# A change to a kernel

A Trainium2 kernel in Tile. Each change is traced through the code before it is run; then its result is given, and at the end why.

## The inputs

From the reference program:

~~~python
D_MODEL = 1024
BATCH = 1
SEQ = 512
DEPTH = 2
GRID_W = 64
CTX_LEN = 256
D_MIX = D_MODEL
HEAD_DIM = 64
D_ATT = D_MIX // 4
D_RWKV = D_MIX // 4
D_POOL = D_MIX // 4
D_FOUR = D_MIX - D_ATT - D_RWKV - D_POOL
N_Q_HEADS = D_ATT // HEAD_DIM
N_KV_HEADS = 2
D_KV = N_KV_HEADS * HEAD_DIM
N_RWKV_HEADS = D_RWKV // HEAD_DIM
POOL_WINDOWS = (2, 4, 8, 16)
N_POOL_GROUPS = 4
POOL_GROUP = D_POOL // N_POOL_GROUPS
N_FOUR_GROUPS = 4
FOUR_GROUP = D_FOUR // N_FOUR_GROUPS
DECAY_RANK = 32
ICL_RANK = 32
GATE_RANK = 64
D_FF = 2816
Q_BLOCK = 128
ROPE_THETA = 10000.0
LN_EPS = 1e-5
QK_EPS = 1e-6
GN_EPS = 64e-5
N_SUB = 3
DEEPNORM_ALPHA = (2 * DEPTH) ** 0.25
DEEPNORM_BETA = (8 * DEPTH) ** -0.25
SPLIT_SIZES = (D_ATT, D_KV, D_KV, D_RWKV, D_RWKV, D_RWKV, D_RWKV, D_POOL, D_FOUR)
D_IN = D_ATT + 2 * D_KV + 4 * D_RWKV + D_POOL + D_FOUR
kernel_name = "hybrid_headgroup_dit_block"
F32 = jnp.float32
~~~

The reference program's inputs, by name, type and shape:

~~~text
x: float32 [1, 512, 1024]
c: float32 [1, 1024]
ctx: float32 [1, 256, 1024]
c_ctx: float32 [1024]
w_mod: float32 [2, 1024, 9216]
b_mod: float32 [2, 9216]
ln_g: float32 [2, 3, 1024]
ln_b: float32 [2, 3, 1024]
w_ffn_in: float32 [2, 2, 1024, 5632]
w_ffn_out: float32 [2, 2, 2816, 1024]
w_in: float32 [2, 1024, 2048]
q_norm_g: float32 [2, 64]
k_norm_g: float32 [2, 64]
rwkv_mu: float32 [2, 6, 256]
decay_w0: float32 [2, 2, 256]
decay_w1: float32 [2, 2, 256, 32]
decay_w2: float32 [2, 2, 32, 256]
icl_a0: float32 [2, 2, 256]
icl_a1: float32 [2, 2, 256, 32]
icl_a2: float32 [2, 2, 32, 256]
gate_g1: float32 [2, 256, 64]
gate_g2: float32 [2, 64, 256]
k_k: float32 [2, 256]
k_a: float32 [2, 256]
r_k: float32 [2, 4, 64]
gn_g: float32 [2, 256]
gn_b: float32 [2, 256]
pool_w: float32 [2, 4, 64, 64]
pool_scale: float32 [2, 256]
fourier_w: float32 [2, 256, 256]
w_out: float32 [2, 1024, 1024]
~~~

## The kernel

This version passes the check below. Parts that the changes do not touch are left out, as marked.

~~~python
import math
from contextlib import ExitStack
import numpy as np
import concourse.bass as bass
import concourse.tile as tile
from concourse import mybir
from concourse.masks import make_identity
F32 = mybir.dt.float32
F32R = mybir.dt.float32r
BF16 = mybir.dt.bfloat16
AF = mybir.ActivationFunctionType
ALU = mybir.AluOpType
AX = mybir.AxisListType
PSUM = bass.MemoryType.PSUM
DRAM = bass.MemoryType.DRAM
D = 1024
SEQ = 512
CTX = 256
DEPTH = 2
# ... lines 20 to 22 left out
ALPHA = (2 * DEPTH) ** 0.25
# ... lines 24 to 27 left out
NTOK = {"L": SEQ, "C": CTX}
TILES = {"L": (0, 1, 2, 3), "C": (4, 5)}
TOK0 = {"L": CTX, "C": 0}
GRID_W = 64
MID = (5, 7)
BUFS = {"q": 33, "f": 4, "w": 8, "raw": 4}
class K:
    def __init__(self, ctx, tc, A):
        self.tc, self.nc, self.A = tc, tc.nc, A
        self.ctx = ctx
        self.const = ctx.enter_context(tc.tile_pool(name="const", bufs=1))
        self.sb = ctx.enter_context(tc.tile_pool(name="sb", bufs=1))
        self.small = ctx.enter_context(tc.tile_pool(name="small", bufs=1))
        self.dram = ctx.enter_context(tc.tile_pool(name="dram", bufs=1, space=DRAM))
# ... lines 42 to 44 left out
        self.gate = {}
        self.res = {}
        nc = self.nc
        self.ident = self.const.tile([128, 128], F32, name="ident")
# ... lines 49 to 54 left out
        self.half = self.const.tile([128, 1], F32, name="half")
        nc.vector.memset(self.half[:], 0.5)
    def nm(self, base):
        self.uid += 1
        return f"{base}_{self.uid}"
    def slot(self, shape, dt=F32, name="q", tag="q"):
        return self.sb.tile(shape, dt, tag=tag, name=self.nm(name), bufs=BUFS[tag])
    def sm(self, shape, name, bufs=2, dt=F32):
        return self.small.tile(shape, dt, tag=name, name=self.nm(name), bufs=bufs)
    def ps(self, shape, name="ps", tag="ps"):
        return self.psum.tile(shape, F32, tag=tag, name=self.nm(name), bufs=self.psum_bufs[tag])
# ... lines 66 to 71 left out
    def unit(self, src):
        nc = self.nc
        raw = self.slot([128, 1024], name="raw", tag="raw")
        nc.sync.dma_start(raw[:], src)
        hi = self.slot([128, 1024], F32R, "whi", "w")
        lo = self.slot([128, 1024], F32R, "wlo", "w")
        nc.scalar.copy(hi[:], raw[:])
        nc.vector.tensor_tensor(lo[:], raw[:], hi[:].bitcast(F32), op=ALU.subtract)
        return hi, lo
    def split(self, hi, lo, src):
        self.nc.scalar.copy(hi, src)
        self.nc.vector.tensor_tensor(lo, src, hi.bitcast(F32), op=ALU.subtract)
    def mm3(self, out, st, mv, start, stop):
        nc = self.nc
        nc.tensor.matmul(out, st[0], mv[0], start=start, stop=False)
        nc.tensor.matmul(out, st[0], mv[1], start=False, stop=False)
        nc.tensor.matmul(out, st[1], mv[0], start=False, stop=stop)
# ... lines 89 to 96 left out
    def first_load(self):
# ... lines 98 to 121 left out
        for s in range(2):
            t = self.scrow["LC"[s]] = self.slot([128, 1024], name="scrow")
            for half in range(2):
                p = self.ps([128, 512], "srp")
                for k in range(4):
                    kk = half * 4 + k
# ... lines 128 to 136 left out
        self.load_x("C")
    def first_cols(self, k, s):
# ... lines 139 to 147 left out
        elif s == "L":
# ... lines 149 to 152 left out
            row = self.slot([2, 256], name="rfirst", tag="f")
            nc.scalar.copy(row[:], p[0:2, 0:256])
            for x in range(2):
                nc.tensor.transpose(p[:, 256 + 2 * x:258 + 2 * x], row[:, x * 128:(x + 1) * 128], self.ident[0:2, 0:2])
            nc.vector.tensor_tensor(c[:, :, :, k], p[:, 256:260].rearrange("p (x s) -> p x s", x=2),
                                    b[:, :, k, None].to_broadcast([128, 2, 2]), op=ALU.add)
    def mod_alloc(self, l, sub, streams="LC"):
        nc = self.nc
        b = self.sm([128, 24], "bmod", bufs=3)
        nc.sync.dma_start(b[:], self.A["b_mod"][l, :, sub * 24:(sub + 1) * 24])
        for s in streams:
            self.mod[l, sub, s] = self.sm([128, 24], f"mod{s}", bufs=3)
        self.mod[l, sub, "b"] = b
    def mod_chunk(self, l, sub, i, streams="LC"):
# ... lines 167 to 174 left out
    def mod_tasks(self, l, sub, plan):
        return [(lambda i=i: self.mod_chunk(l, sub, i, [s for s in plan if i < plan[s]]))
                for i in range(max(plan.values()))]
    def mod_finish(self, l, sub, s, n=24, a=0):
        m = self.mod[l, sub, s]
        self.nc.vector.tensor_tensor(m[:, a:n], m[:, a:n], self.mod[l, sub, "b"][:, a:n], op=ALU.add)
    def make_gate(self, l, sub, s, factor):
        nc = self.nc
        m = self.mod[l, sub, s]
        g = self.slot([128, 1024], name="gate")
        for half in range(2):
            p = self.ps([128, 512], "gps")
            for k in range(4):
                kk = half * 4 + k
                nc.tensor.matmul(p[:, k * 128:(k + 1) * 128],
                                 m[:, 16 + kk:17 + kk].to_broadcast([128, 128]), self.ident[:],
                                 start=True, stop=True)
            nc.scalar.mul(g[:, half * 512:(half + 1) * 512], p[:], factor)
        self.gate[s] = g
    def affine_cols(self, l, sub, s, ln):
        nc = self.nc
        m = self.mod[l, sub, s]
        gp = self.sm([128, 8], f"gp{s}", bufs=2)
        bp = self.sm([128, 8], f"bp{s}", bufs=2)
        nc.vector.tensor_scalar(gp[:], m[:, 8:16], 1.0, None, op0=ALU.add)
        if ln is None:
            nc.vector.tensor_copy(bp[:], m[:, 0:8])
        else:
            gc = self.sm([128, 2, 8], "lncol", bufs=2)
            nc.sync.dma_start(gc[:], self.A["ln_cols"][ln[0], ln[1]])
            nc.vector.tensor_tensor(bp[:], gp[:], gc[:, 1], op=ALU.mult)
            nc.vector.tensor_tensor(bp[:], bp[:], m[:, 0:8], op=ALU.add)
            nc.vector.tensor_tensor(gp[:], gp[:], gc[:, 0], op=ALU.mult)
        return gp, bp
    def load_x(self, s):
        for i, t in enumerate(TILES[s]):
            self.res[t] = self.slot([128, 1024], name="res")
            self.nc.sync.dma_start(self.res[t][:], self.A["x" if s == "L" else "ctx"][i * 128:(i + 1) * 128, :])
    def to_h(self, s, gp, bp, before=None):
        nc = self.nc
        n = NTOK[s]
        per = 1024 // n
        h = {}
        for k in range(8):
            if k % per == 0:
                hi = self.slot([128, per, n], F32R, f"hhi{s}")
                lo = self.slot([128, per, n], F32R, f"hlo{s}")
# ... lines 222 to 224 left out
            for i, t in enumerate(TILES[s]):
                nc.tensor.transpose(p[:, i * 128:(i + 1) * 128], self.res[t][:, k * 128:(k + 1) * 128], self.ident[:])
            nc.scalar.activation(hi[:, k % per], p[:], AF.Identity, scale=gp[:, k:k + 1], bias=bp[:, k:k + 1])
# ... lines 228 to 232 left out
            eng = nc.gpsimd if k % 2 else nc.vector
            eng.tensor_tensor(lo[:, k % per], h32[:], hi[:, k % per].bitcast(F32), op=ALU.subtract)
            h[k] = (hi[:, k % per], lo[:, k % per])
        return h
    def layer_norm(self, t):
        nc = self.nc
        r = self.res[t]
        st = self.sm([128, 2, 6], "bnst", bufs=3)
        mv = self.sm([128, 2], "bnmv", bufs=3)
        rs = self.sm([128, 1], "rstd", bufs=3)
        for i in range(2):
            nc.vector.bn_stats(st[:, i], r[:, i * 512:(i + 1) * 512])
# ... lines 245 to 249 left out
    def rows(self, ln, factor):
        nc = self.nc
        out = []
        for i in range(2):
            t = self.slot([128, 1024], name="abrow")
            nc.sync.dma_start(t[:], self.A["ln_rows"][ln[0], ln[1], i:i + 1].to_broadcast([128, 1024]))
            if factor != 1.0:
                nc.scalar.mul(t[:], t[:], factor)
            out.append(t)
        return out
    def scale_res(self, t, ab):
        nc = self.nc
        r = self.res[t]
        nc.gpsimd.tensor_tensor(r[:], r[:], ab[0][:], op=ALU.mult)
        nc.gpsimd.tensor_tensor(r[:], r[:], ab[1][:], op=ALU.add)
# ... lines 265 to 268 left out
    def unspill(self, t):
        d = self.res[t]
        r = self.slot([128, 1024], name="res")
        self.nc.sync.dma_start(r[:], d[:])
        self.res[t] = r
    def evac(self, p, t, s, dh):
        nc = self.nc
        y = self.slot([128, 512], name="y", tag="f")
        sl = slice(dh * 512, (dh + 1) * 512)
        nc.vector.tensor_tensor(y[:], p[:], self.gate[s][:, sl], op=ALU.mult)
        nc.vector.tensor_tensor(self.res[t][:, sl], self.res[t][:, sl], y[:], op=ALU.add)
# ... lines 280 to 282 left out
    def g1(self, ws, fs, s, h, act, mixed=False, mid=None):
        if mixed:
            parts = [self.g1_out(f, s, act) for f in fs]
            todo = [(a, i, k) for k in range(8) for a in range(len(fs)) for i in range(2)]
        else:
            parts = []
            todo = [(a, i, k) for a in range(len(fs)) for i in range(2) for k in range(8)]
# ... lines 290 to 298 left out
    def g1_out(self, f, s, act):
        n = NTOK[s]
        if s == "L":
            pg, pu = self.ps([128, n], "pg")[:], self.ps([128, n], "pu")[:]
            a = self.slot([128, 2, n], F32R, "actL")
            act[s, f] = (a[:, 0], a[:, 1])
        else:
            p = self.ps([128, 2, n], "pgu")
            pg, pu = p[:, 0], p[:, 1]
# ... lines 308 to 318 left out
    def g2_half(self, l, j, fs, dh, act, streams):
# ... lines 320 to 322 left out
                p[t] = self.ps([128, 512], "py")
        for f in fs:
            if f % 2 == 0:
                u = [x[:].rearrange("p (f d) -> p f d", f=2) for x in self.unit(self.A["w_ffn_out"][l, j, f // 2, dh])]
            for s in streams:
                for i, t in enumerate(TILES[s]):
                    hi, lo = act[s, f]
# ... lines 330 to 335 left out
    def g2_last(self, l, j, fs, act, streams, done):
# ... lines 337 to 341 left out
        for s in streams:
            for i, t in enumerate(TILES[s]):
                c = slice(i * 128, (i + 1) * 128)
                for dh in range(2):
                    p = self.ps([128, 512], "py")
                    for f in fs:
                        hi, lo = act[s, f]
# ... lines 349 to 353 left out
    def ffn(self, l, j, streams, to_h, done, bg=(), pre=None, w01=None):
# ... lines 355 to 380 left out
    def mixer_params(self, l):
        nc, A = self.nc, self.A
        P = {}
# ... lines 384 to 419 left out
        col = P["cols"]
# ... lines 421 to 429 left out
        for fc in range(2):
            src = P["lora1"][:, fc, 0:128].rearrange("p (d t r) -> p d t r", d=2, t=2)
# ... lines 432 to 437 left out
        for fc in range(2):
# ... lines 439 to 441 left out
        for fc in range(2):
# ... lines 443 to 457 left out
    def w_in_qkv(self, l, h, to_h, streams, last):
        nc = self.nc
        us = [[x[:].rearrange("p (k c) -> p k c", k=2) for x in self.unit(self.A["w_qkv"][l, kp])] for kp in range(4)]
        z = {}
        h["L"] = to_h("L")
        for s in streams:
            c0 = 256 if (last and s == "C") else 0
            for i, t in enumerate(TILES[s]):
# ... lines 466 to 470 left out
                for k in range(8):
                    u = us[k // 2]
                    hi, lo = h[s][k]
# ... lines 474 to 482 left out
    def rwkv_in(self, l, h, P, streams, emit):
        nc = self.nc
        e = P["e"]
        R = {}
# ... lines 487 to 492 left out
            def f(s, p):
                n = NTOK[s]
                z, su = R[s, "zu"], R[s, "su"]
                nc.scalar.copy(z[:, fc], p[:])
                nc.vector.tensor_tensor(su[:, fc, 1:n - 1], z[:, fc, 0:n - 2], z[:, fc, 2:n], op=ALU.add)
                nc.vector.tensor_copy(su[:, fc, 0:n:n - 1], z[:, fc, 1:n - 1:n - 3])
            return f
        def sink_mix(name, mi, fc):
            def f(s, p):
                n = NTOK[s]
                o = R[s, name]
                b = self.slot([128, n], name="mixb", tag="f")
                nc.scalar.mul(o[:, fc], p[:], e[:, fc, mi:mi + 1])
                nc.scalar.mul(b[:], p[:], e[:, fc, 6 + mi:7 + mi])
                nc.vector.tensor_tensor(o[:, fc, 1:], o[:, fc, 1:], b[:, :n - 1], op=ALU.add)
                nc.vector.tensor_tensor(o[:, fc, :n - 1], o[:, fc, :n - 1], b[:, 1:], op=ALU.add)
            return f
        for fc in range(2):
            self.w_in_fm(l, 10 + fc, h, streams, sink_u(fc))
        self.lora1(P, R, streams)
        for fc in range(2):
            self.w_in_fm(l, 6 + fc, h, streams, sink_mix("k", 1, fc))
        for fc in range(2):
            self.w_in_fm(l, 8 + fc, h, streams, sink_mix("v", 2, fc))
        self.knorm(P, R, streams)
        for fc in range(2):
            self.w_in_fm(l, 4 + fc, h, [s for s in streams if s in emit], sink_mix("r", 0, fc))
        return R
    def lora1(self, P, R, streams):
# ... lines 522 to 524 left out
        G = Ah[0:64]
# ... lines 526 to 550 left out
    def knorm(self, P, R, streams):
        nc = self.nc
        col = P["cols"]
        nk = self.sm([128, 2, 1], "nkk")
        nc.vector.tensor_scalar(nk[:], col[:, :, 6:7], math.sqrt(0.5), None, op0=ALU.mult)
        for s in streams:
            n = NTOK[s]
            nt = n // 128
# ... lines 559 to 566 left out
            rs = self.sm([128, nt, 4], f"krs{s}")
# ... lines 568 to 575 left out
            for fc in range(2):
                pb = self.ps([128, n], "pkb", "rk")
                nc.tensor.matmul(pb[:], self.chselT[:, fc * 128:(fc + 1) * 128], rT, start=True, stop=True)
                nc.vector.scalar_tensor_tensor(R[s, "kk"][:, fc], k[:, fc], nk[:, fc], pb[:], op0=ALU.mult, op1=ALU.mult)
    def group_decay(self, P, R, s, d, o, emit, first):
# ... lines 581 to 586 left out
        E, En = gb[:, 0], gb[:, 1]
# ... lines 588 to 595 left out
        for fc in range(2):
# ... lines 597 to 604 left out
        for fc in range(2):
# ... lines 606 to 608 left out
        for fc in range(2):
            nc.scalar.activation(ta[:, fc], p[:, fc], AF.Tanh, scale=0.5, bias=e[:, fc, 14 + d:15 + d])
        for fc in range(2):
            nc.scalar.activation(kf[:, fc], ta[:, fc], AF.Identity, scale=e[:, fc, 12:13], bias=e[:, fc, 13:14])
        kd = kf
        kds = R[s, "kds"][:, :, o:o + 256] if emit else None
        if emit and (s, o) not in first:
# ... lines 616 to 619 left out
        return dict(E=E, En=En, ta=ta, kd=kd, pc=pc, kds=late)
    def group_start(self, P, R, s, off, emit, first):
        nc = self.nc
        G = {"s": s, "off": off, "emit": emit}
# ... lines 624 to 629 left out
    def group_pair(self, R, G, cp):
        nc = self.nc
        s, off, emit = G["s"], G["off"], G["emit"]
        nx = 2 if emit else 1
        AR = self.slot([128, 2, 2, 2, 2, 64], name="AR")
        BK = self.slot([128, 2, 2, 2, 2, 64], name="BK", tag="w")
        A = self.slot([128, 32, 32], name="NTX", tag="w")
        NT = A[64:96]
        ch = slice(128 * cp, 128 * cp + 128)
        cq = "p f (c q) -> p f c q"
        mul = lambda o, a, b: nc.vector.tensor_tensor(o, a, b, op=ALU.mult)
        H = {"G": G, "cp": cp, "gram": [], "A": A, "AR": AR}
        for d in range(2):
            D = G["D"][d]
# ... lines 644 to 647 left out
            E, En = [D[n][:, :, ch].rearrange(cq, c=2) for n in ("E", "En")]
            o = off[d]
            kk = nat(R[s, "kk"], o)
# ... lines 651 to 663 left out
            for fc in range(2):
                for c in range(2):
                    for hh in range(2):
                        q = slice(64 * hh, 64 * hh + 64)
# ... lines 668 to 670 left out
            for hh in range(2):
                nc.vector.tensor_tensor(gr[:, 4 * hh:4 * hh + 4, 0:64 * nx], p[hh][:].rearrange("p f c q -> p (f c) q")[:, :, 0:64 * nx],
                                        self.cmask[:, d, None, 0:64 * nx].to_broadcast([128, 4, 64 * nx]), op=ALU.mult)
            for b in range(2):
                q = slice(32 * b, 32 * b + 32)
                nc.scalar.mul(NT[:, :, 16 * b + 8 * d:16 * b + 8 * d + 8].rearrange("p t u -> p u t"), gr[q, :, 32 * b:32 * b + 32], -1.0)
            H["gram"].append(gr)
        T = self.slot([128, 2, 2, 256], name="bkT")
        UV = self.slot([128, 2, 2, 256], name="uv")
        for d in range(2):
            p = self.ps([128, 2, 256], "pbk", "rk")
            for c in range(2):
                for fc in range(2):
                    nc.tensor.transpose(p[:, c, fc * 128:(fc + 1) * 128], BK[:, d, fc, c].rearrange("p x q -> p (x q)"), self.ident[:])
            nc.scalar.copy(T[:, d], p[:])
        p = self.ps([128, 2, 256], "pv", "rk")
        for d in range(2):
            v = R[s, "v"][:, :, off[0] + 128 * cp:off[0] + 128 * cp + 128] if d == 0 else G["vr"][:, :, ch]
            for fc in range(2):
                nc.tensor.transpose(p[:, d, fc * 128:(fc + 1) * 128], v[:, fc], self.ident[:])
        for c in range(2):
            nc.scalar.copy(UV[64:128, :, c], p[64 * c:64 * c + 64])
        H["T"], H["UV"] = T, UV
        if cp:
            for D in G["D"]:
                if D["kds"] is not None:
                    nc.gpsimd.tensor_tensor(D["kds"], D["kds"], D["kd"], op=ALU.add)
        return H
    def group_solve(self, H):
        nc = self.nc
        A = H["A"]
        X1T, XT, NT = A[0:32], A[32:64], A[64:96]
        fl = "p a b -> p (a b)"
        def w(shape, name):
            return self.slot(shape, name=name, tag="w")
        M = w([128, 32, 32], "M")
        nc.vector.transpose(M[0:32].rearrange(fl), NT.rearrange(fl))
        nc.scalar.copy(M[32:64], M[0:32])
        nc.gpsimd.tensor_copy(M[64:96], M[0:32])
        nc.vector.transpose(M[96:128].rearrange(fl), NT.rearrange(fl))
        XS = w([128, 1024], "Xs")
        X, tmp, Pm = XS[:, 0:256].rearrange("p (t i) -> p t i", i=32), XS[:, 256:512], XS[0:32, 512:1024].rearrange("p (u t) -> p u t", t=32)
# ... lines 713 to 724 stand in the diff
        Xb = M[0:32].rearrange("p (x t) u -> p x t u", x=4)
        for x in range(4):
            nc.vector.transpose(Xb[:, x].rearrange(fl), X[32 * x:32 * x + 32].rearrange(fl))
        nc.vector.transpose(X1T.rearrange(fl), XT.rearrange(fl))
        p = self.ps([32, 16, 32], "pm1", "sv")
        for u in range(16):
            nc.tensor.matmul(p[:, u], H["gram"][u // 8][0:32, u % 8, 32:64], X1T[:, :, u], start=True, stop=True)
        nc.scalar.mul(Pm, p[:], -1.0)
        for d in range(2):
            gr = H["gram"][d]
            nc.gpsimd.memset(gr[32:64, :, 0:32], 0.0)
            for b in range(2):
                us = slice(16 * b + 8 * d, 16 * b + 8 * d + 8)
                for x in range(4):
                    eng = nc.gpsimd.tensor_copy if x % 2 else nc.scalar.copy
                    eng(gr[32 * b:32 * b + 32, :, 32 * b + x:32 * b + 32:4], Xb[:, x, :, us].rearrange("p t u -> p u t"))
        p = self.ps([32, 16, 32], "pm2", "sv")
        for u in range(16):
            nc.tensor.matmul(p[:, u].rearrange("p (t x) -> p x t", x=4), Pm[:, u], Xb[:, :, :, 16 + u], start=True, stop=True)
        for d in range(2):
            nc.scalar.copy(H["gram"][d][0:32, :, 32:64], p[:, 8 * d:8 * d + 8])
    def chain(self, R, H, final):
        nc = self.nc
        G, cp = H["G"], H["cp"]
        s, off, emit = G["s"], G["off"], G["emit"]
        nx = 2 if emit else 1
        m = 64 * nx
        for cc in range(2):
            c = 2 * cp + cc
            for d in range(2):
                for fc in range(2):
                    S = self.S[d, fc]
                    AR, T, UV = H["AR"][:, d, fc, cc], H["T"][:, d, cc], H["UV"][:, d, cc]
                    gr = H["gram"][d]
                    PC = G["PC"][d][:, fc, c:c + 1]
                    fsl = slice(fc * 128, fc * 128 + 128)
                    hd = [(slice(fc * 128 + 64 * x, fc * 128 + 64 * x + 64), slice(64 * x, 64 * x + 64), 4 * x + 2 * fc + cc)
                          for x in range(2)]
                    bank = self.ps([128, 3, 128], "pch", "ch")
# ... lines 764 to 767 left out
                    Wz = self.sm([64, 128], "Wz", bufs=4)
                    nc.scalar.copy(Wz[:], z[0:64])
                    if emit:
# ... lines 771 to 775 left out
                    if emit:
                        for fh, h, u in hd:
                            nc.tensor.matmul(z[64:128, h], gr[0:64, u, 64:128], UV[0:64, fh], start=False, stop=(h.start == 64))
                    if not (final and c == 3):
                        SP = self.sm([128, 128], "SP", bufs=4)
                        nc.scalar.mul(SP[:], S, PC)
                        nc.tensor.matmul(pS, T[:, fsl], UV[:, fsl], start=True, stop=True)
                        for fh, h, u in hd:
                            nc.vector.scalar_tensor_tensor(S[h, h], pS[h, h], PC[h], SP[h, h], op0=ALU.mult, op1=ALU.add)
                    if emit:
                        a = off[d] // 64 + (c if d == 0 else 3 - c)
                        Y = R[s, "Y"][64 * (a % 2):64 * (a % 2) + 64, a // 2, fsl]
                        if (s, a, fc) in self.ywritten:
                            nc.vector.tensor_tensor(Y, Y, z[64:128], op=ALU.add)
# ... lines 790 to 807 stand in the diff
        nc.vector.tensor_tensor(dl, st[:, :, 1], st[:, :, 4], op=ALU.subtract)
        nc.vector.tensor_tensor(dl, dl, dl, op=ALU.mult)
        nc.vector.tensor_tensor(var, st[:, :, 2], st[:, :, 5], op=ALU.add)
        nc.vector.tensor_scalar(var, var, 1.0 / 64, GN_EPS, op0=ALU.mult, op1=ALU.add)
# ... lines 812 to 834 stand in the diff
        t1 = self.slot([128, 1024], name="kTqC")
        t2 = self.slot([128, 1024], name="vqC")
        kT, V = t1[:, 0:768], t2[:, 0:768].rearrange("p (t e) -> p t e", t=6)
        F["k"] = kT
        qt = self.slot([128, 2, SEQ], name="qT")
        qT = {"L": [qt[:, 0], qt[:, 1]], "C": [t1[:, 768:1024], t2[:, 768:1024]]}
        for s in streams:
            qon = not (last and s == "C")
            if qon:
                F["q", s] = qT[s]
            for i, t in enumerate(TILES[s]):
# ... lines 846 to 850 left out
                ss = self.sm([128, 6], "qss")
                nc.vector.tensor_reduce(ss[:, 0:nh], sq[:, 0, 0:nh], axis=AX.X, op=ALU.add)
                nc.vector.tensor_scalar(ss[:, 0:nh], ss[:, 0:nh], 1.0 / 64, QK_EPS, op0=ALU.mult, op1=ALU.add)
                nc.gpsimd.tensor_tensor(ss[:, 0:nh], ss[:, 0:nh], self.neghalf[:, 0:nh], op=ALU.pow)
                nc.vector.tensor_tensor(zh, zh, ss[:, 0:nh, None].to_broadcast([128, nh, 64]), op=ALU.mult)
                if qon:
                    zq = zz[:, 0:256].rearrange("p (h e) -> p h e", e=64)
                    nc.vector.tensor_tensor(zq, zq, P["qkg"][:, None, 0:64].to_broadcast([128, 4, 64]), op=ALU.mult)
                zk = zz[:, 256:384].rearrange("p (h e) -> p h e", e=64)
                nc.vector.tensor_tensor(zk, zk, P["qkg"][:, None, 64:128].to_broadcast([128, 2, 64]), op=ALU.mult)
                src = zh
                if s == "L":
                    c2 = self.crope[:, 0, i, None, :].to_broadcast([128, 6, 64])
                    s2 = self.crope[:, 1, i, None, :].to_broadcast([128, 6, 64])
# ... lines 865 to 869 left out
                    src = ro
                p = self.ps([128, 3, 128], "pqT", "ch")
                nc_ = 3 if qon else 1
                for c in range(nc_):
                    nc.tensor.transpose(p[:, c], src[:, 2 * c:2 * c + 2].rearrange("p h e -> p (h e)"), self.ident[:])
                if qon:
                    for x in range(2):
                        nc.scalar.copy(F["q", s][x][:, i * 128:(i + 1) * 128], p[:, x])
                nc.scalar.copy(kT[:, TOK0[s] + i * 128:TOK0[s] + (i + 1) * 128], p[:, nc_ - 1])
                nc.scalar.copy(V[:, t], zz[:, 384:512])
                F["v"][t] = V[:, t]
        return F
    def attend(self, F, s, mix):
        units = [(i, h2, kv) for i in range(NTOK[s] // 128) for h2 in range(2) for kv in range(2)]
        prev = None
        for u in units + [None]:
            E = self.att_soft(F, s, u) if u else None
            if prev:
                self.att_out(F, s, mix, *prev)
            prev = (u, E)
            yield
    def att_soft(self, F, s, unit):
        nc = self.nc
        i, h2, kv = unit
        nk = 768 if s == "L" else 256
        r = slice(64 * kv, 64 * kv + 64)
        E = self.slot([128, nk], name="pexp", tag="f")
        mx = self.sm([128, 6], "mx", bufs=4)
        pieces = [(0, 256), (256, 768)] if nk == 768 else [(0, 256)]
        for x, (a, b) in enumerate(pieces):
            p = self.ps([128, b - a], "psc")
            nc.tensor.matmul(p[:], F["q", s][h2][r, i * 128:(i + 1) * 128], F["k"][r, a:b], start=True, stop=True)
            nc.vector.tensor_tensor_reduce(out=E[:, a:b], in0=p[:], in1=self.zero[:].to_broadcast([128, b - a]), op0=ALU.add, op1=ALU.max, scale=1.0,
                                           scalar=-3.0e38, accum_out=mx[:, x:x + 1])
# ... lines 904 to 910 stand in the diff
        i, h2, kv = unit
        nk = 768 if s == "L" else 256
        keys = [4, 5, 0, 1, 2, 3][:nk // 128]
        pieces = [(0, 256), (256, 768)] if nk == 768 else [(0, 256)]
        ET = self.slot([128, nk], name="pT", tag="f")
        for (a, b) in pieces:
            p = self.ps([128, b - a], "ppT")
            for c in range(a, b, 128):
                nc.tensor.transpose(p[:, c - a:c - a + 128], E[:, c:c + 128], self.ident[:])
            nc.scalar.copy(ET[:, a:b], p[:])
        po = self.ps([128, 128], "po")
        for x, t in enumerate(keys):
            nc.tensor.matmul(po[64 * h2:64 * h2 + 64], F["v"][t][:, 64 * kv:64 * kv + 64], ET[:, x * 128:(x + 1) * 128],
                             start=(x == 0), stop=(x == len(keys) - 1))
        nc.scalar.copy(mix[s][64 * h2:64 * h2 + 64, kv, i * 128:(i + 1) * 128], po[64 * h2:64 * h2 + 64])
    def pool_in(self, l, h, streams):
        nc = self.nc
        Z = {}
        for fc in range(2):
            t = self.slot([128, 1024], name="zpool")
            Z["L", fc] = t[:, 0:528]
            Z["C", fc] = t[:, 528:800]
            for s in streams:
                n = NTOK[s]
                nc.vector.memset(Z[s, fc][:, 0:8], 0.0)
                nc.vector.memset(Z[s, fc][:, n + 8:n + 16], 0.0)
            self.w_in_fm(l, 12 + fc, h, streams, lambda s, p: nc.scalar.copy(Z[s, fc][:, 8:8 + NTOK[s]], p[:]))
        return Z
    def pool_mix(self, P, Z, s, mix):
        nc = self.nc
        n = NTOK[s]
        col = P["cols"]
        for fc in range(2):
            z = Z[s, fc]
            a = self.slot([128, n + 16], name="pa", tag="f")
            b = self.slot([128, n + 16], name="pb", tag="f")
            add = lambda o, x, y: nc.vector.tensor_tensor(o, x, y, op=ALU.add)
            N = n + 16
            add(a[:, 1:N], z[:, 0:N - 1], z[:, 1:N])
            add(b[:, 2:N - 1], a[:, 1:N - 2], a[:, 3:N])
            if fc == 0:
                w = (a, b)
            else:
                add(a[:, 4:N - 3], b[:, 2:N - 5], b[:, 6:N - 1])
                add(b[:, 8:N - 7], a[:, 4:N - 11], a[:, 12:N - 3])
                w = (a, b)
            out = self.slot([128, n], name="pooled", tag="f")
            for x in range(2):
                r = slice(64 * x, 64 * x + 64)
                q = w[x]
                ed = q[r, 8:8 + n].rearrange("p (a b) -> p a b", b=8)[:, ::n // 8 - 1]
                nc.vector.tensor_tensor(ed, ed, self.cpool[r, fc, 0:16].rearrange("p (a b) -> p a b", b=8), op=ALU.mult)
                nc.vector.scalar_tensor_tensor(out[r], q[r, 8:8 + n], self.cpool[r, fc, 16:17], z[r, 8:8 + n],
# ... lines 964 to 970 stand in the diff
        if "C" in streams:
            Z["C"] = self.slot([128, 2, CTX], name="zfC")[:]
        for fc in range(2):
            self.w_in_fm(l, 14 + fc, h, streams, lambda s, p: nc.scalar.copy(Z[s][:, fc], p[:]))
        return Z
    def four_tables(self):
        t = {s: self.slot([128, 1024], name="ftab", tag="f") for s in "LC"}
        self.nc.sync.dma_start(t["L"][:], self.A["k_fL"])
        self.nc.sync.dma_start(t["C"][:, 0:256], self.A["k_fC"])
        return t
    def four_mix(self, P, Z, tabs, s, mix):
        nc = self.nc
        n = NTOK[s]
        m = n // 2
        nt = m // 128
        cs, Zs = P["cs"], Z[s]
        tab = tabs[s][:, 0:nt * 2 * m].rearrange("p (t c) -> p t c", t=nt)
        eo = self.slot([128, 2, 2, m], name="feo", tag="f")
        for x, op in enumerate((ALU.add, ALU.subtract)):
            nc.vector.tensor_tensor(eo[:, x, :, 1:m], Zs[:, :, 1:m], Zs[:, :, n - 1:m:-1], op=op)
        nc.vector.tensor_copy(eo[:, 0, :, 0:1], Zs[:, :, 0:1])
        nc.vector.memset(eo[:, 1, :, 0:1], 0.0)
        y = self.slot([128, 1024], name="fz", tag="f")
        W = tabs["C"][:, 256:256 + 2 * (m + 1)] if s == "L" else y[:, 512:512 + 2 * (m + 1)]
        W = W.rearrange("p (f t) -> p f t", f=2)
        sc = 1.0 / math.sqrt(64.0 * n)
        for x in range(2):
            w = (m + 2 - x) // 2
            nc.vector.tensor_scalar(W[:, :, x::2], Zs[:, :, m:m + 1].to_broadcast([128, 2, w]), sc * (1 - 2 * x), None, op0=ALU.mult)
        for t in range(nt):
            p = self.ps([128, 2, 256], "pfz", "rk")
            for x in range(2):
                for fc in range(2):
                    nc.tensor.matmul(p[:, x], eo[:, x, fc, t * 128:(t + 1) * 128], cs[:, fc, x], start=(fc == 0), stop=(fc == 1))
            nc.scalar.copy(y[:, t * 512:(t + 1) * 512], p[:].rearrange("p x f -> p (x f)"))
        for fc in range(2):
            p = self.ps([128, n], "pf", "ch")
            for g in range(2):
                nc.tensor.matmul(p[:, 0:m + 1], cs[:, g, 0, fc * 128:(fc + 1) * 128], W[:, g], start=(g == 0), stop=False)
            for x in range(2):
                c = (slice(0, m + 1), slice(m + 1, n))[x]
# ... lines 1012 to 1043 stand in the diff
        streams = ["L", "C"]
        emit = ["L"] if last else ["L", "C"]
        self.emit = emit
        both = "C" in emit
        z = self.w_in_qkv(l, h, to_h, streams, last)
        for s in emit:
            for t in TILES[s]:
                self.spill(t)
        P = self.mixer_params(l)
# ... lines 1053 to 1068 stand in the diff
            R["C", "kds"], R["C", "Y"] = t[:, 0], t[:, 1]
# ... lines 1070 to 1086 stand in the diff
                for n in ("kds", "Y"):
                    R["L", n] = self.slot([128, 2, SEQ], name=n + "L")[:]
                R["L", "Y"] = R["L", "Y"].rearrange("p a (b c) -> p (a b) c", c=256)
            g = self.group_start(P, R, s, off, em, first)
            for cp in range(2):
                H = self.group_pair(R, g, cp)
                self.group_solve(H)
                fill(4)
                if prev:
                    with hot():
                        self.chain(R, prev, False)
# ... lines 1098 to 1119 stand in the diff
        return d
    def fetch(self, d):
        t = self.slot(list(d.shape), name="mixback")
        self.nc.sync.dma_start(t[:], d[:])
        return t[:]
def backbone(ctx, tc, A, out):
# ... lines 1126 to 1130 left out
    cols = {}
    def finish(l, sub, plan, ln):
        for s, n in plan.items():
            k.mod_finish(l, sub, s, n)
            cols[s] = k.affine_cols(l, sub, s, ln)
    def to_h(s):
        return k.to_h(s, *cols[s])
    late = []
    def first_h(s):
        si = "LC".index(s)
        h = k.to_h(s, k.cfirst[:, 1, si], k.cfirst[:, 0, si], k.first_cols)
        late.extend(TILES[s])
        if s == "C":
            for t in late:
                nc.scalar.mul(k.res[t][:], k.res[t][:], ALPHA)
        return h
    def next_h(scale):
        def f(s):
            h = to_h(s)
            scale(s)
            return h
        return f
    for l in range(DEPTH):
        last = l == DEPTH - 1
        st = ["L", "C"]
        st2 = ["L"] if last else st
        bg = []
        if l > 0:
            k.mod_rows()
            for s in st:
                k.make_gate(l, 0, s, 0.5)
        else:
            bg += [lambda i=i: k.mod_chunk(0, 0, i, st) for i in range(16, 24)]
            def gates():
                for s in st:
                    k.mod_finish(0, 0, s, 24, 16)
                    k.make_gate(0, 0, s, 0.5)
# ... lines 1168 to 1170 left out
        bg += k.mod_tasks(l, 1, {"L": 24, "C": 16 if last else 24})
        bg += k.mod_tasks(l, 2, {"L": 24} if last else {"L": 24, "C": 24})
        def pre():
            for s in st2:
                k.mod_finish(l, 2, s)
            finish(l, 1, {"L": 24, "C": 16 if last else 24}, (l, 0))
        def scaler(ln):
            ab = {}
            def f(s):
                if not ab:
                    ab[0] = k.rows(ln, ALPHA)
                for t in TILES[s]:
                    k.scale_res(t, ab[0])
# ... lines 1184 to 1197 stand in the diff
        def gates2():
            for s in st2:
                k.make_gate(l, 2, s, 0.5)
        bg.append(gates2)
        pre = None
        if not last:
            k.mod_rows()
            k.mod_alloc(l + 1, 0)
            bg += k.mod_tasks(l + 1, 0, {"L": 24, "C": 24})
            pre = lambda: finish(l + 1, 0, {"L": 24, "C": 24}, (l, 2))
        k.ffn(l, 1, st2, next_h(scaler((l, 1))), ldone, bg, pre)
        if last:
            ab = k.rows((l, 2), 1.0)
            for t in TILES["L"]:
                r = k.res[t]
                nc.vector.tensor_tensor(r[:], r[:], ab[0][:], op=ALU.mult)
                nc.vector.tensor_tensor(r[:], r[:], ab[1][:], op=ALU.add)
# ... lines 1215 to 1217 left out
def tables():
# ... lines 1219 to 1222 left out
    same = (s // 64) == (t // 64)
# ... lines 1224 to 1230 left out
    for a in range(2):
        r = slice(a * 64, a * 64 + 64)
# ... lines 1233 to 1243 left out
    rows = (np.arange(n) // GRID_W).astype(f)
    cols = (np.arange(n) % GRID_W).astype(f)
# ... lines 1246 to 1272 left out
    for st, n in (("L", SEQ), ("C", CTX)):
# ... lines 1274 to 1280 left out
def layout(inp):
    o = {}
    L = DEPTH
# ... lines 1284 to 1307 left out
    mu = inp["rwkv_mu"].reshape(L, 6, 2, 128).transpose(0, 3, 2, 1)
# ... lines 1309 to 1313 left out
    lo = np.concatenate([w1[:, 0], a1[:, 0], w1[:, 1], a1[:, 1], inp["gate_g1"]], 2)
# ... lines 1315 to 1322 left out
def kernel(**inputs):
# ... lines 1324 to 1327 left out
    A = {n: nc.dram_tensor("in_" + n, a.shape, mybir.dt.from_np(a.dtype), kind="ExternalInput").ap() for n, a in arrays.items()}
# ... lines 1329 to 1334 left out
~~~

## The check

Each version is built for the chip and then run in the instruction-level simulator with its race detector on. The run must end, and the outputs must be finite and agree with the reference within bounds. A version can fail by a data race, a semaphore race, a deadlock, NaN or inf, wrong values, a read of memory that it has not written, or a refusal by the build. The simulator fills memory that was never written with NaN and refuses most reads of bytes that still belong to an earlier tile. Tile gives a tile its slot at its first write; tiles of one tag take their slots in the order in which the code first writes them, while other ready work may be reordered; a deadlock over slots is found when the kernel is built.

## Change 1, to the kernel above

~~~diff
--- before.py
+++ after.py
@@ -713,12 +713,13 @@
         nc.gpsimd.memset(XS[:, 0:256], 0.0)
         for x in range(4):
             nc.gpsimd.memset(XS[32 * x:32 * x + 32, x:256:36], 1.0)
+        eng = nc.gpsimd if H["cp"] else nc.vector
         for j in range(31, 0, -1):
             a = j // 4
             tv = tmp[:, 0:(8 - a) * j].rearrange("p (t i) -> p t i", i=j)
-            nc.vector.tensor_tensor(tv, M[:, j:j + 1, 0:j].to_broadcast([128, 8 - a, j]),
-                                    X[:, a:8, j:j + 1].to_broadcast([128, 8 - a, j]), op=ALU.mult)
-            nc.vector.tensor_tensor(X[:, a:8, 0:j], X[:, a:8, 0:j], tv, op=ALU.add)
+            eng.tensor_tensor(tv, M[:, j:j + 1, 0:j].to_broadcast([128, 8 - a, j]),
+                              X[:, a:8, j:j + 1].to_broadcast([128, 8 - a, j]), op=ALU.mult)
+            eng.tensor_tensor(X[:, a:8, 0:j], X[:, a:8, 0:j], tv, op=ALU.add)
         for x in range(4):
             eng = nc.scalar.copy if x % 2 else nc.gpsimd.tensor_copy
             eng(XT[:, :, x::4], X[32 * x:32 * x + 32].rearrange("p t i -> p i t"))
@@ -790,18 +791,17 @@
                         else:
                             nc.scalar.copy(Y, z[64:128])
                             self.ywritten.add((s, a, fc))
-    def rwkv_out(self, P, R, s, mix):
-        nc = self.nc
-        n = NTOK[s]
-        nt = n // 128
+    def rwkv_out(self, P, R, s, mix, tiles, tag):
+        nc = self.nc
         col = P["cols"]
-        Y = R[s, "Y"]
-        ng = 4 * nt
-        gq = self.sm([128, ng * 10], f"gn{s}", bufs=1)
+        ng = 8
+        sel = slice(tiles[0], tiles[1] + 1, tiles[1] - tiles[0])
+        two = lambda ap: ap.rearrange("p (t q) -> p t q", q=128)[:, sel]
+        gq = self.sm([128, ng * 10], "gn", bufs=2)
         st = gq[:, 0:ng * 6].rearrange("p (g c) -> p g c", c=6)
-        Yv = Y.rearrange("p t (h e) -> p (t h) e", h=4)
+        Yv = [R[s, "Y"][:, t, h * 64:h * 64 + 64] for t in tiles for h in range(4)]
         for g in range(ng):
-            nc.vector.bn_stats(st[:, g], Yv[:, g])
+            nc.vector.bn_stats(st[:, g], Yv[g])
         mu, dl, var, rs = [gq[:, ng * (6 + i):ng * (7 + i)] for i in range(4)]
         nc.vector.tensor_tensor(mu, st[:, :, 1], st[:, :, 4], op=ALU.add)
         nc.vector.tensor_scalar(mu, mu, 0.5, None, op0=ALU.mult)
@@ -812,23 +812,23 @@
         nc.vector.scalar_tensor_tensor(var, dl, 0.25, var, op0=ALU.mult, op1=ALU.add)
         nc.gpsimd.tensor_tensor(rs, var, self.neghalf[:, 0:ng], op=ALU.pow)
         for g in range(ng):
-            nc.vector.tensor_scalar(Yv[:, g], Yv[:, g], mu[:, g:g + 1], rs[:, g:g + 1], op0=ALU.subtract, op1=ALU.mult)
-        for fc in range(2):
-            rk = R[s, "kds"][:, fc]
-            nc.vector.tensor_tensor(rk, rk, R[s, "r"][:, fc], op=ALU.mult)
-            pb = self.ps([128, n], "pbon", "ch")
-            nc.tensor.matmul(pb[:], P["rkbo"][:, fc], rk, start=True, stop=True)
-            bv = R[s, "v"][:, fc]
-            nc.vector.tensor_tensor(bv, bv, pb[:], op=ALU.mult)
-            pg = self.ps([128, n], "pgate", "ch")
-            nc.tensor.matmul(pg[:], P["g2"][:, fc * 128:(fc + 1) * 128], R["G"][:, TOK0[s]:TOK0[s] + n], start=True, stop=True)
-            pt = self.ps([128, n], "pyT", "ch")
-            for t in range(nt):
-                nc.tensor.transpose(pt[:, t * 128:(t + 1) * 128], Y[:, t, fc * 128:(fc + 1) * 128], self.ident[:])
-            m = mix[s][:, fc]
+            nc.vector.tensor_scalar(Yv[g], Yv[g], mu[:, g:g + 1], rs[:, g:g + 1], op0=ALU.subtract, op1=ALU.mult)
+        for fc in range(2):
+            rk = two(R[s, "kds"][:, fc])
+            nc.vector.tensor_tensor(rk, rk, two(R[s, "r"][:, fc]), op=ALU.mult)
+            p = self.ps([128, 2, 2, 128], "pbon", tag)
+            pt = self.ps([128, 2, 128], "pyT", tag)
+            pb, pg = p[:, 0], p[:, 1]
+            nc.tensor.matmul(pb, P["rkbo"][:, fc], rk, start=True, stop=True)
+            nc.tensor.matmul(pg, P["g2"][:, fc * 128:(fc + 1) * 128], two(R["G"][:, TOK0[s]:TOK0[s] + NTOK[s]]), start=True, stop=True)
+            bv = two(R[s, "v"][:, fc])
+            nc.vector.tensor_tensor(bv, bv, pb, op=ALU.mult)
+            for i, t in enumerate(tiles):
+                nc.tensor.transpose(pt[:, i], R[s, "Y"][:, t, fc * 128:(fc + 1) * 128], self.ident[:])
+            m = two(mix[:, fc])
             nc.scalar.activation(m, pt[:], AF.Identity, scale=col[:, fc, 11:12], bias=col[:, fc, 12:13])
             nc.vector.tensor_tensor(m, m, bv, op=ALU.add)
-            nc.vector.tensor_tensor(m, m, pg[:], op=ALU.mult)
+            nc.vector.tensor_tensor(m, m, pg, op=ALU.mult)
     def qk_prep(self, P, z, streams, last):
         nc = self.nc
         F = {"v": {}}
@@ -904,7 +904,7 @@
         nc.vector.tensor_scalar(mx[:, 2:3], mx[:, 0:1], mx[:, len(pieces) - 1:len(pieces)], -0.125, op0=ALU.max, op1=ALU.mult)
         nc.scalar.activation(E[:], E[:], AF.Exp, bias=mx[:, 2:3], scale=0.125, accum_out=mx[:, 3:4])
         nc.vector.reciprocal(mx[:, 4:5], mx[:, 3:4])
-        nc.gpsimd.tensor_scalar(E[:], E[:], mx[:, 4:5], None, op0=ALU.mult)
+        nc.scalar.mul(E[:], E[:], mx[:, 4:5])
         return E
     def att_out(self, F, s, mix, unit, E):
         nc = self.nc
@@ -964,7 +964,7 @@
                                                op0=ALU.mult, op1=ALU.subtract)
             p = self.ps([128, n], "ppool")
             nc.tensor.matmul(p[:], self.poolw[:, fc], out[:], start=True, stop=True)
-            nc.scalar.mul(mix[s][:, fc], p[:], col[:, fc, 13:14])
+            nc.scalar.mul(mix[:, fc], p[:], col[:, fc, 13:14])
     def four_in(self, l, h, streams):
         nc = self.nc
         Z = {"L": self.slot([128, 2, SEQ], name="zfL")[:]}
@@ -1012,32 +1012,56 @@
                 for t in range(nt):
                     nc.tensor.matmul(p[:, c], y[:, t * 512 + x * 256 + fc * 128:t * 512 + x * 256 + (fc + 1) * 128], tab[:, t, c],
                                      start=(x == 1 and t == 0), stop=(t == nt - 1))
-            o = mix[s][:, fc]
+            o = mix[:, fc]
             nc.scalar.copy(o[:, 0:m + 1], p[:, 0:m + 1])
             nc.vector.tensor_tensor(o[:, m + 1:n], o[:, m - 1:0:-1], p[:, n - 1:m:-1], op=ALU.subtract)
             nc.vector.tensor_tensor(o[:, 1:m], o[:, 1:m], p[:, m + 1:n], op=ALU.add)
-    def w_out(self, l, mixes, streams, done):
-        nc = self.nc
-        for dh in range(2):
-            us = [[x[:].rearrange("p (k c) -> p k c", k=2) for x in self.unit(self.A["w_out"][l, kp, dh])] for kp in range(4)]
-            for s in streams:
-                for i, t in enumerate(TILES[s]):
-                    hi, lo = self.wo_parts(mixes, s, i, dh)
-                    p = self.ps([128, 512], "pwo", ("ps", "ch")[i % 2])
-                    for k in range(8):
-                        u = us[k // 2]
-                        self.mm3(p[:], (hi[:, k], lo[:, k]), (u[0][:, k % 2], u[1][:, k % 2]), k == 0, k == 7)
-                    self.evac(p, t, s, dh)
-                    if dh == 1:
-                        done(s, t)
-    def wo_parts(self, mixes, s, i, dh):
-        if dh == 0:
-            hi = self.slot([128, 8, 128], F32R, "mhi")
-            lo = self.slot([128, 8, 128], F32R, "mlo")
-            for m in range(4):
-                self.split(hi[:, 2 * m:2 * m + 2], lo[:, 2 * m:2 * m + 2], mixes[m][s][:, :, i * 128:(i + 1) * 128])
-            self.wo[s, i] = (hi, lo)
-        return self.wo[s, i]
+    def wo_split(self, src, parts=None):
+        if parts is None:
+            parts = [self.slot(list(src.shape), F32R, x)[:] for x in ("mhi", "mlo")]
+        self.split(parts[0], parts[1], src)
+        return parts
+    def w_out_units(self, l, dh):
+        return [[x[:].rearrange("p (k c) -> p k c", k=2) for x in self.unit(self.A["w_out"][l, kp, dh])] for kp in range(4)]
+    def w_out_tile(self, us, parts, s, i, dh):
+        p = self.ps([128, 512], "pwo", ("ps", "sv", "ps")[self.wox % 3])
+        self.wox += 1
+        for k in range(8):
+            hi, lo = parts[k // 2][s]
+            c = slice(i * 128, (i + 1) * 128)
+            u = us[k // 2]
+            self.mm3(p[:], (hi[:, k % 2, c], lo[:, k % 2, c]), (u[0][:, k % 2], u[1][:, k % 2]), k == 0, k == 7)
+        self.evac(p, TILES[s][i], s, dh)
+    def w_out(self, l, mixes, both, done, back):
+        parts = [{} for _ in range(4)]
+        us = self.w_out_units(l, 0)
+        self.wox = 0
+        if both:
+            for a, m in ((mixes["fC"], (2, 3)), (mixes["C"], (0, 1))):
+                hi, lo = self.wo_split(a)
+                for x in range(2):
+                    parts[m[x]]["C"] = (hi[:, x], lo[:, x])
+            back("C")
+            self.make_gate(l, 1, "C", 1.0)
+            for i in range(2):
+                self.w_out_tile(us, parts, "C", i, 0)
+        for m in (2, 3, 0):
+            parts[m]["L"] = self.wo_split(self.fetch(mixes["L", m]) if m > 1 else mixes["L", m])
+        back("L")
+        self.make_gate(l, 1, "L", 1.0)
+        q = lambda ap: ap.rearrange("p f (t q) -> p f t q", q=128)
+        src = q(mixes["L", 1])
+        parts[1]["L"] = [self.slot([128, 2, SEQ], F32R, x)[:] for x in ("mhi", "mlo")]
+        dst = [q(x) for x in parts[1]["L"]]
+        for sel in (slice(1, 3), slice(0, 4, 3)):
+            for f in range(2):
+                self.split(dst[0][:, f, sel], dst[1][:, f, sel], src[:, f, sel])
+        for i in (1, 2, 0, 3):
+            self.w_out_tile(us, parts, "L", i, 0)
+        us = self.w_out_units(l, 1)
+        for s, i in [("L", i) for i in (1, 2, 0, 3)] + [("C", i) for i in range(2)] * both:
+            self.w_out_tile(us, parts, s, i, 1)
+            done(s, TILES[s][i])
     def mixer(self, l, to_h, done, last, back=None):
         h = {}
         nc = self.nc
@@ -1053,16 +1077,18 @@
         zp = self.pool_in(l, h, emit)
         F = self.qk_prep(P, z, streams, last)
         zf = self.four_in(l, h, emit)
-        mixes = [{} for _ in range(4)]
-        def mixed(m, f, *a):
-            mixes[m]["L"] = self.slot([128, 2, SEQ], name="mixL")[:]
-            if both:
-                mixes[m]["C"] = self.slot([128, 2, CTX], name="mixC")[:]
+        mixes = {}
+        tabs = self.four_tables()
+        fm = {s: [self.slot([128, 2, SEQ], name="mixL")[:] for _ in range(2)] if s == "L" else
+              self.slot([128, 2, 2, CTX], name="mixC") for s in emit}
+        for m, f in ((2, lambda s, o: self.pool_mix(P, zp, s, o)), (3, lambda s, o: self.four_mix(P, zf, tabs, s, o))):
             for s in emit:
-                f(P, *a, s, mixes[m])
-                mixes[m][s] = self.stash(mixes[m][s], f"mix{m}{s}")
-        mixed(2, self.pool_mix, zp)
-        mixed(3, self.four_mix, zf, self.four_tables())
+                o = fm[s][m - 2] if s == "L" else fm[s][:, m - 2]
+                f(s, o)
+                if s == "L":
+                    mixes["L", m] = self.stash(o, f"mix{m}L")
+        if both:
+            mixes["fC"] = self.stash(fm["C"][:], "mixfC")
         R = self.rwkv_in(l, h, P, streams, emit)
         if both:
             t = self.slot([128, 2, 2, CTX], name="kdsYC")
@@ -1070,17 +1096,18 @@
         first = set()
         self.ywritten = set()
         hot = self.tc.high_priority
-        att = None
         def fill(n):
             for _ in range(n):
-                next(att, None)
-        mixes[0]["L"] = self.slot([128, 2, SEQ], name="mixL")[:]
-        nc.gpsimd.memset(mixes[0]["L"][:, 0, 0:1], 0.0)
+                next(todo, None)
+        att = {"L": self.slot([128, 2, SEQ], name="mixL")[:]}
+        nc.gpsimd.memset(att["L"][:, 0, 0:1], 0.0)
         if both:
             t = self.slot([128, 2, 2, CTX], name="mixC")
             nc.gpsimd.memset(t[:, 0, 0, 0:1], 0.0)
-            mixes[0]["C"], mixes[1]["C"] = t[:, 0], t[:, 1]
-        att = (x for st in emit for x in self.attend(F, st, mixes[0]))
+            mixes["C"] = t[:]
+            att["C"] = t[:, 0]
+        todo = (x for st in emit[::-1] for x in self.attend(F, st, att))
+        mixes["L", 0] = att["L"]
         prev = None
         for s, off, em in (("C", (0, 0), both), ("L", (0, 256), True), ("L", (256, 0), True)):
             if s == "L" and off[0] == 0:
@@ -1098,22 +1125,17 @@
                 prev = H
             if s == "L" and off[0] == 0 and both:
                 with hot():
-                    self.rwkv_out(P, R, "C", mixes[1])
+                    self.rwkv_out(P, R, "C", mixes["C"][:, 1], (0, 1), "ch")
         with hot():
+            rw = mixes["L", 1] = self.slot([128, 2, SEQ], name="mixL")[:]
+            self.rwkv_out(P, R, "L", rw, (1, 2), "rk")
             self.chain(R, prev, True)
-            mixes[1]["L"] = self.slot([128, 2, SEQ], name="mixL")[:]
-            self.rwkv_out(P, R, "L", mixes[1])
+            self.rwkv_out(P, R, "L", rw, (0, 3), "rk")
         fill(100)
-        self.wo = {}
-        for m in (2, 3):
-            for s in emit:
-                mixes[m][s] = self.fetch(mixes[m][s])
-        if back:
-            back()
-        for s in emit:
-            self.make_gate(l, 1, s, 1.0)
-        self.w_out(l, mixes, emit, done)
+        if both:
+            mixes["fC"] = self.fetch(mixes["fC"])
         self.dbg = dict(R=R, mixes=mixes, F=F)
+        self.w_out(l, mixes, both, done, back)
     def stash(self, ap, name):
         d = self.dram.tile(list(ap.shape), F32, tag=name, name=self.nm(name), bufs=1)
         self.nc.sync.dma_start(d[:], ap)
@@ -1184,14 +1206,14 @@
             return f
         k.ffn(l, 0, st, first_h if l == 0 else next_h(scaler((l - 1, 2))), ldone, bg, pre, k.w01 if l == 0 else None)
         k.psum_phase({"ps": 2, "rk": 2, "ch": 3, "sv": 1})
-        def back():
-            for s in st2:
-                cols[s] = k.affine_cols(l, 2, s, (l, 1))
-            ab = k.rows((l, 0), ALPHA)
-            for s in st2:
-                for t in TILES[s]:
-                    k.unspill(t)
-                    k.scale_res(t, ab)
+        ab = {}
+        def back(s):
+            cols[s] = k.affine_cols(l, 2, s, (l, 1))
+            if not ab:
+                ab[0] = k.rows((l, 0), ALPHA)
+            for t in TILES[s]:
+                k.unspill(t)
+                k.scale_res(t, ab[0])
         k.mixer(l, to_h, ldone, last, back)
         k.psum_phase({"ps": 8})
         bg = []
~~~

### Trace

1. The diff's hunks, in order.
 - `group_solve`: the substitution loop runs on `nc.gpsimd` when `H["cp"]` is 1, else on `nc.vector`; it touches `M`, `X`, `tmp` (tag "w").
 - `rwkv_out`: takes two tiles and a PSUM tag; `gn` becomes [128, 80] with bufs 2; `pb` and `pg` share one bank tile `p`; `pt` is another.
 - `att_soft`: the scaling of `E` moves from GpSimd to `nc.scalar.mul`.
 - `pool_mix`, `four_mix`: write to `mix[:, fc]` in place of `mix[s][:, fc]`.
 - `w_out` and helpers: new order of splits, PSUM tags "ps" and "sv", counter `self.wox`.
 - `mixer`: `tabs = self.four_tables()` (tag "f") moves ahead of the pool and Fourier mixing; `fm`, stash keys, attention order and the early `rwkv_out` change.
 - `back`: called per stream with a shared `ab`.

2. Substitution loop. At j=31, a=7, `tv` is [128, 1, 31]; at j=16, a=4, it takes 64 columns; at j=15, a=3, 75; at j=1, a=0, 8. All fit the 256 columns of `tmp`. Every operand is SBUF, so GpSimd may use it; the Trainium skill's PSUM page bars that engine only from PSUM. `M` is written by the transposes and copies before the loop, `X` by the memsets. Tile tracks these operands. `eng` is rebound only after the loop. Closed.

3. Does the early `rwkv_out` read `Y` before it is complete? The pending chain is L with off (256, 0), cp=1, c=2 and 3. For d=0, a = 4+2 and 4+3, which is tile 3; for d=1, a = 0+1 and 0+0, tile 0. The cp=0 chain of that group covered a=4,5 (tile 2) and a=3,2 (tile 1), and the previous group covered the other direction. Tiles 1 and 2 therefore have both directions. The in-place product on `R["L","v"]` follows the transposes into `UV` in `group_pair`, and `kds` was summed there under `if cp:`. The early call is sound.

4. Bank contents in `rwkv_out`. `p` holds 2*2*128 = 512 fp32, exactly one 2 KiB bank. The second `start=True` clears written bits and not data, as the Trainium skill says of PSUM, and neither `pb` nor `pg` accumulates afterwards. The slices are `slice(1,3,1)`, `slice(0,4,3)` and `slice(0,2,1)`, selecting the intended tiles. `neghalf[:, 0:8]` is narrower than the 16 columns used before for L. No fault here.

5. `nc.scalar.mul(E[:], E[:], mx[:, 4:5])` takes a per-partition scalar, the form of `nc.scalar.mul(SP[:], S, PC)`; `mx[:, 4:5]` is written by the reciprocal just above. Fine.

6. Mix shapes. `fm["L"][0]` is [128, 2, 512] and `fm["C"][:, 0]` is [128, 2, 256]; `mix[:, fc]` gives [128, 512] or [128, 256]. These agree with `p[:]` in `pool_mix` and with `o` in `four_mix`.

7. Tag "f" has `BUFS = {"q": 33, "f": 4, "w": 8, "raw": 4}`, so four slots. The new order is `tabs = self.four_tables()` and then the loop over m=2 (`pool_mix`) and m=3 (`four_mix`). `four_tables` makes two tiles with `tag="f"` for `"LC"` and writes both by `dma_start`, in either layer. Previously the call was an argument of `mixed(3, ...)`, evaluated after `mixed(2, ...)` had traced all its pool work.

8. Can the tables' slots come back before the pool work needs them? `tabs["L"]` is read as `tab` in `four_mix` for L. `tabs["C"]` receives and supplies `W` for L, through `tabs["C"][:, 256:...]`, and supplies the table for C. All those accesses are in m=3, after every `pool_mix` call. Both slots stay held through the pool stage, leaving two.

9. First trip of `pool_mix`, m=2, s="L", fc=0. `a` (`pa`) is first written by `add(a[:, 1:N], ...)`: third slot. `b` (`pb`) is first written by `add(b[:, 2:N - 1], ...)`: fourth slot. `out` (`pooled`, also `tag="f"`) is first written by the `scalar_tensor_tensor` at x=0, reading `q = w[0] = a`; at x=1 it reads `b`. This is a fifth simultaneous tile: ftab, ftab, pa, pb, pooled.

10. Can one of the four be freed first? `pa` is released only after its last reader, which is the very instruction waiting to write `pooled`. `pb` is last read at x=1, writing the other half of the same `pooled`. The two tables wait for `four_mix`. That function's `feo` and `fz` tiles also carry tag "f" and are first written after `pooled` in code order, so they cannot overtake it to finish the tables' readers. The wait cycle is closed.

11. Could reordering rescue it by letting the table DMAs run later? First writes of one tag keep code order, and the table DMAs precede `pa`. Other work being reordered does not change that. The earlier code peaked at three "f" tiles in pool and at four in Fourier (two tables, `feo`, `fz`), so four slots sufficed; the new placement needs five.

12. Remaining places, briefly. `self.wox` is set to 0 before any `w_out_tile`; `todo` is bound before `fill` runs; `mixes["fC"]` is stashed and fetched with shape [128, 2, 2, 256], 4 KiB per partition; `cols[s]` and `ab[0]` are filled inside `back`. Each part entry is stored before the matmuls that use it. No earlier failure appears.

13. Weighing: the arithmetic, tile completeness and PSUM sharing of the new code hold. The early `four_tables` call does not: in layer 0, two tables plus `pa` and `pb` fill all four "f" slots while `pooled` needs another, on every schedule. A slot deadlock found at build is expected, ahead of any value or race question.

Verdict before the run: it deadlocks (chance of passing: 4 in 100).

### Result

The version deadlocked.

~~~text
DeadlockException: Deadlock detected!
Tile pcol_2631_18432 (needed by I-18433, InstDMACopy from kernel.py::385) is waiting for a slot of tag 'pcol' of pool 'small' (bufs=1); all of that tag's slots are held by pcol_692_4887.
Tile lncol_2502_17803 (needed by I-17804, InstDMACopy from kernel.py::204) is waiting for a slot of tag 'lncol' of pool 'small' (bufs=2); all of that tag's slots are held by lncol_1934_13556, lncol_1937_13565.
Tile pooled_754_5318 (needed by I-5320, InstTensorScalarPtr from kernel.py::963) is waiting for a slot of tag 'f' of pool 'sb' (bufs=4); all of that tag's slots are held by ftab_747_5307, ftab_748_5308, pa_752_5314, pb_753_5315.
Tile whi_822_5745 (needed by I-5747, InstTensorCopy from kernel.py::78) is waiting for a slot of tag 'w' of pool 'sb' (bufs=8); all of that tag's slots are held by whi_792_5453, whi_797_5515, whi_808_5613, whi_815_5679, wlo_793_5454, wlo_798_5516, wlo_809_5614, wlo_816_5680.
If the tiles on a line above must be live at the same time, raise bufs= for their tag or give some of them another tag.
  line 1352, in kernel: with tile.TileContext(nc, schedule_with_timeline_sim=True) as tc:
~~~

## Trying a fix

Steps 7 to 10 found this: in the third line `pooled_754` waits on tag 'f', whose four slots are held by ftab_747, ftab_748, pa_752 and pb_753. The tables must again be loaded after all `pool_mix` calls. The other waits likely follow from this one.

~~~diff
--- before.py
+++ after.py
@@ -1079,8 +1079,9 @@
         zf = self.four_in(l, h, emit)
         mixes = {}
-        tabs = self.four_tables()
         fm = {s: [self.slot([128, 2, SEQ], name="mixL")[:] for _ in range(2)] if s == "L" else
               self.slot([128, 2, 2, CTX], name="mixC") for s in emit}
         for m, f in ((2, lambda s, o: self.pool_mix(P, zp, s, o)), (3, lambda s, o: self.four_mix(P, zf, tabs, s, o))):
+            if m == 3:
+                tabs = self.four_tables()
             for s in emit:
                 o = fm[s][m - 2] if s == "L" else fm[s][:, m - 2]
~~~

Pooling then holds three "f" tiles, `pa`, `pb` and `pooled`, and the Fourier stage four, two tables, `feo` and `fz`, as before the change. The lambda reads `tabs` only when called at m=3, after its assignment. No slot or byte is added. The remaining risk is a fault hidden behind the deadlock, mainly in tag "q" with the earlier `rw` tile or in the new `w_out` order; about 26 full tiles there fit 33 slots. Chance of passing: 84 in 100.

The patched version passed the check.

The pass confirms that placing `four_tables` behind the m = 2 trips removes the slot wait and that no other fault the check can find was behind it; the patched version was not run on a chip. The patch cures the fault for the check. It gives up only the early start of the two table loads, ahead of the pool work; the other hunks stay and passed together, none tested alone.

## Why change 1 failed

The deciding rule comes from the stated check: a tile takes its slot at its first write, and first writes of one tag keep code order, so a tile written early and read late holds its slot through every stage between. Before the change, the argument in `mixed(3, self.four_mix, zf, self.four_tables())` was evaluated only after `mixed(2, ...)` had traced its pool work, which kept the tables out of the pool stage.

On a chip. The build stops while the instructions are being ordered, so no program exists and nothing reaches a chip.

The trace in hindsight. Steps 7 to 10 decided it and hold, and step 11's counts of three and four "f" tiles for the old placement hold again in the patched version, which passed.

Steps 2 to 6 and 12, on the substitution loop, tile completeness and PSUM sharing, were not run in the failing version, as the build stopped first. The patched version keeps those lines and passed the simulator. Step 12's "No earlier failure appears" covers only printed lines.

To carry over. When an allocation that writes its tiles is moved earlier, count the tiles of its tag that are live between the new place and their last readers against `bufs`, the first trip of every stage in between included.
